# A change to a kernel

A Trainium2 kernel in raw Bass. Each change is traced through the code before it is run; then its result is given, and at the end why.

## The inputs

From the reference program:

~~~python
D_MODEL = 1024
BATCH = 1
SEQ = 256
DEPTH = 2
DEC_BATCH = 8
DEC_SEQ = 4
PAST_LEN = 1024
PAGE_SIZE = 128
HEAD_DIM = 64
LRU_WIDTH = D_MODEL // 2
LRU_BLOCKS = 8
LRU_BLOCK_W = LRU_WIDTH // LRU_BLOCKS
LRU_C = 8.0
CONV_W = 4
SWA_HEADS = (D_MODEL // 2) // HEAD_DIM
SWA_KV_HEADS = 2
SWA_GROUP = SWA_HEADS // SWA_KV_HEADS
SWA_WINDOW = 128
EVEN_MIX = LRU_WIDTH + SWA_HEADS * HEAD_DIM
DIL_WINDOWS = (128, 512, 2048)
DIL_RATES = (1, 4, 16)
N_DIL = 3
DIL_HEADS = 8
ODD_IN = N_DIL * 3 * DIL_HEADS * HEAD_DIM
ODD_MIX = DIL_HEADS * HEAD_DIM
BAND_BLOCK = 128
N_EXPERTS = 64
N_EXPERT_GROUPS = 8
TOPK_GROUPS = 4
TOP_K = 8
D_EXPERT = 256
D_SHARED = 256
ROUTED_SCALE = 2.5
MOE_BLOCK = 128
LN_EPS = 1e-5
DEEPNORM_ALPHA = (2 * DEPTH) ** 0.25
DEEPNORM_BETA = (8 * DEPTH) ** -0.25
N_EVEN = (DEPTH + 1) // 2
N_ODD = DEPTH // 2
kernel_name = 'hybrid_lru_swa_dilated_moe_step'
F32 = jnp.float32
~~~

The reference program's inputs, by name, type and shape:

~~~text
x_prompt: float32 [1, 256, 1024]
x_sample: float32 [8, 4, 1024]
state_lru_h: float32 [1, 8, 512]
state_lru_conv: float32 [1, 8, 3, 512]
cache_swa_kv: float32 [1, 8, 128, 2, 2, 64]
cache_dil1_kv: float32 [1, 8, 128, 2, 8, 64]
cache_dil2_kv: float32 [1, 8, 512, 2, 8, 64]
cache_dil3_kv: float32 [1, 8, 1024, 2, 8, 64]
w_in_even: float32 [1, 1024, 1792]
conv_w: float32 [1, 4, 512]
conv_b: float32 [1, 512]
w_rgate: float32 [1, 8, 64, 64]
b_rgate: float32 [1, 512]
w_igate: float32 [1, 8, 64, 64]
b_igate: float32 [1, 512]
lru_lambda: float32 [1, 512]
swa_sinks: float32 [1, 8]
w_out_even: float32 [1, 1024, 1024]
w_in_odd: float32 [1, 1024, 4608]
w_out_odd: float32 [1, 512, 1024]
ln1_g: float32 [2, 1024]
ln1_b: float32 [2, 1024]
ln2_g: float32 [2, 1024]
ln2_b: float32 [2, 1024]
w_router: float32 [2, 1024, 64]
router_bias: float32 [2, 64]
w_exp_gate: float32 [2, 64, 1024, 256]
w_exp_up: float32 [2, 64, 1024, 256]
w_exp_down: float32 [2, 64, 256, 1024]
w_sh_gate: float32 [2, 1024, 256]
w_sh_up: float32 [2, 1024, 256]
w_sh_down: float32 [2, 256, 1024]
~~~

## The kernel

This version passes the check below. Parts that the changes do not touch are left out, as marked.

~~~python
from contextlib import ExitStack
import numpy as np
import concourse.bass as bass
from concourse import mybir
F32 = mybir.dt.float32
I32 = mybir.dt.int32
BF16 = mybir.dt.bfloat16
ALU = mybir.AluOpType
ACT = mybir.ActivationFunctionType
AX = mybir.AxisListType
P = 128
D = 1024
NC = D // P
NPR, NSA = 256, 32
NT = NPR + NSA
NTP = 3 * P
NB, TS = 8, 4
ROWS = (P, P, NSA)
HD = 64
# ... lines 20 to 25 left out
RING = 4
# ... lines 27 to 40 left out
OLD = 7 * P
DEC_W = OLD + 3 * NSA
# ... lines 43 to 46 left out
def tables():
    slopes = 2.0 ** -(np.arange(1, NH + 1))
    row = np.arange(P)
    bb, h, t = row // 32, (row % 32) // TS, row % TS
# ... lines 51 to 69 left out
        same = (4 * g + bb)[:, None] == nb_[None, :]
# ... lines 71 to 80 left out
    before = (g8[None, :] < g8[:, None]).astype(np.float32).reshape(1, 64)
# ... lines 82 to 93 left out
class Chain:
    def __init__(self, eng, sem):
        self.eng, self.sem, self.n = eng, sem, 0
    def __call__(self, ins):
        self.n += 1
        ins.then_inc(self.sem, 1)
        self.eng.wait_ge(self.sem, self.n)
def slope8(h):
    return -8.0 * 2.0 ** -(h + 1)
def build(nc, a, o):
    ctx = ExitStack()
    with ctx:
# ... lines 106 to 111 left out
        ps = ctx.enter_context(nc.psum_tensor("ps", [P, 8, BANK], F32))
        ring = sb("ring", [P, RING, SLOT])
        x_tok = sb("x_tok", [P, 3, D])
        xT = sb("xT", [P, NC, NTP])
# ... lines 116 to 125 left out
        before = misc[:, iota0 + PASSES * CAP:iota0 + PASSES * CAP + 64]
# ... lines 127 to 142 left out
        EV, _ = cut([("xr", (LRU_TILES, XRW)), ("xc", (LRU_TILES, CW)), ("rg", (LRU_TILES, CW)),
# ... lines 144 to 148 left out
        OD, _ = cut([("qk", (2, 3, 4 * NT)), ("v", (3, 3, 512)), ("work", (5380,))])
# ... lines 150 to 152 left out
        MO, _ = cut([("x_rest2", (D,)), ("xg", (NC, P)), ("yb", (3, D // 2)), ("y_rest", (D,)),
# ... lines 154 to 171 left out
        s_ring = [[sem(f"s_ring_{layer}_{s}") for s in range(RING)] for layer in range(2)]
# ... lines 173 to 178 left out
        def slot_of(m):
            return m % RING
        def loaded(layer, m):
            return 16 * sum(n for k, n in n_dma[layer].items() if k % RING == m % RING and k <= m)
# ... lines 183 to 187 left out
        def wait_slot(eng, layer, m):
            eng.wait_ge(s_ring[layer][slot_of(m)], loaded(layer, m))
            return ring[:, slot_of(m), :]
        def free_slot(ins, layer, m):
            ins.then_inc(s_free[layer][slot_of(m)], 1)
# ... lines 193 to 209 left out
        def xt_copy(eng, copy, turn, hf, blocks=range(3)):
            for t in blocks:
                eng.wait_ge(s_tp, 2 * (turn * 3 + t) + hf + 1)
                m = ROWS[t]
                src = ps[:, hf, :].rearrange("p (c t) -> p c t", t=P)[:, :, 0:m]
                copy(xT[:, 4 * hf:4 * hf + 4, t * P:t * P + m], src).then_inc(s_tp_copied[hf], 1)
# ... lines 216 to 224 left out
        def col(t, k):
            return stats[0:ROWS[t], t, k:k + 1]
        def wait_residual(eng, turn, t):
            eng.wait_ge(s_ln, LN_ALL * turn + LN_B[turn % 2][t])
# ... lines 229 to 233 left out
        def ln_act(act, turn):
            act.activation(col(0, ROOT), col(0, EPS_COL), ACT.Sqrt)
            def root(t):
                act.wait_ge(s_ln, LN_ALL * turn + LN_S[turn % 2][t])
                m = ROWS[t]
                act.activation(ln_scratch[0:m], x_tok[0:m, t, :], ACT.Square, bias=col(t, MINUS_MEAN),
                               accum_out=col(t, SQUARES)).then_inc(s_rt_ln, 1)
                act.wait_ge(s_rt_ln, LN_ALL_ACT * turn + 2 * t + 1)
                act.activation(col(t, ROOT), col(t, SQUARES), ACT.Sqrt, bias=col(t, EPS_COL),
                               scale=1 / D).then_inc(s_rt_ln, 1)
# ... lines 244 to 349 left out
        def ev_proj_pe(pe, tiles):
            pe.wait_ge(s_tp_copied[0], 3)
            pe.wait_ge(s_tp_copied[1], 3)
            for k in tiles:
# ... lines 354 to 358 left out
                bank = 2 + k % 4
# ... lines 360 to 363 left out
                if k % 6 == 5 or k == 13:
                    pe.wait_ge(s_ep, k + 1)
                    pe.sem_inc(s_free[0][slot_of(m)], 1)
# ... lines 367 to 382 left out
        def ev_proj_dve(v):
# ... lines 384 to 395 left out
            for j in DVE_TILES:
# ... lines 397 to 399 left out
                v.tensor_copy(samp[:, :, CONVW - 1:SEQ_S],
                              ps[:, 2 + j, NPR:NT].rearrange("p (b s) -> p b s", s=TS)).then_inc(s_ep_copied[1], 1)
# ... lines 402 to 513 left out
        def ev_kvt_act(act):
            for n, (dst, bank) in enumerate((("vtok", 6), ("ktok", 7))):
                act.wait_ge(s_kvt, n + 1)
                act.activation(EV[dst][:, 0:2, :], ps[:, bank, 0:2 * P].rearrange("p (t n) -> p t n", n=P), ACT.Copy)
                act.activation(EV[dst][0:NSA, 2, :], ps[0:NSA, bank, 2 * P:3 * P], ACT.Copy).then_inc(s_kvt_copied, 1)
        s_s = sem("s_s")
# ... lines 520 to 529 left out
        s_ot = sem("s_ot")
# ... lines 531 to 541 left out
        def banks(first, width):
            return ps[:, first:first + 2, :].rearrange("p b n -> p (b n)")[:, 0:width]
        def prompt_pe(pe, c, between={}):
            L = c.layer
            def scores(n):
# ... lines 547 to 553 left out
                ins.then_inc(s_s, 1)
# ... lines 555 to 562 left out
            def values(n):
# ... lines 564 to 568 left out
                col = c.out_col(h)
# ... lines 570 to 574 left out
            def turn(qb):
                pe.wait_ge(s_oc, 2 * L + qb + 1)
                if qb:
                    pe.wait_ge(s_otc, 2 * L + qb)
                if L == 0:
                    pe.wait_ge(*((s_ptd_copied, 4), (s_so_copied, 1))[qb])
                for i in range(4):
                    ins = pe.transpose(ps[:, 7, i * P:(i + 1) * P], c.osb[:, i * P:(i + 1) * P], ident)
                ins.then_inc(s_ot, 1)
# ... lines 584 to 597 left out
        def prompt_dve(v, c, between={}):
# ... lines 599 to 601 left out
            def finish(qb):
# ... lines 603 to 610 left out
                if qb:
                    v.wait_ge(s_ot, 2 * L + qb)
# ... lines 613 to 623 left out
            for n in range(2 * NH):
                qb, h = divmod(n, NH)
                w = c.width(qb)
                v.wait_ge(s_s, 16 * L + n + 1)
                if n >= c.depth:
                    v.wait_ge(s_pt, 16 * L + n - c.depth + 1)
                v.scalar_tensor_tensor(out=c.s[:, n % c.depth, 0:w], in0=c.dist[qb], scalar=slope8(h),
                                       in1=c.scores(n, w), op0=ALU.mult, op1=ALU.add).then_inc(s_sp, 1)
# ... lines 632 to 645 left out
        def prompt_act(act, c, between={}):
# ... lines 647 to 653 left out
            def copy(n):
                w = c.width(n // NH)
                act.wait_ge(s_pt, 16 * L + n + 1)
                if n >= 2:
                    act.wait_ge(s_pv, 16 * L + n - 1)
                act.activation(c.pt[:, n % 2, 0:w], banks(4, w), ACT.Copy).then_inc(s_ptc, 1)
# ... lines 660 to 664 left out
            def turned(qb):
                act.wait_ge(s_ot, 2 * L + qb + 1)
# ... lines 667 to 688 left out
        def ev_dec_qz(eng_copy, v):
# ... lines 690 to 694 left out
            for s in range(2):
                rows = slice(HD * s, HD * s + HD)
# ... lines 697 to 703 left out
        def ev_dec_pe(pe):
# ... lines 705 to 712 left out
            def scores():
                pe.wait_ge(s_qz, 1)
                pe.wait_ge(s_kd_copied, 2)
                for g in range(2):
                    for bb in range(4):
                        b = 4 * g + bb
                        rows, at = slice(32 * bb, 32 * bb + 32), g * (P + NSA)
# ... lines 720 to 723 left out
            def turn():
                pe.wait_ge(s_sd_dve, 14)
                for g in range(2):
                    pe.transpose(ps[:, 7, 2 * g * P:(2 * g + 1) * P], EV["sd"][:, g, 0:P], ident)
                    ins = pe.transpose(ps[0:NSA, 7, (2 * g + 1) * P:(2 * g + 2) * P], EV["sd"][:, g, P:P + NSA], ident)
                ins.then_inc(s_ptd, 1)
            def values():
# ... lines 731 to 733 left out
                for b in range(NB):
                    out, bb = ps[:, 7, b * 32:b * 32 + 32], b % 4
# ... lines 736 to 747 left out
        def ev_dec_dve(v):
# ... lines 749 to 774 left out
            def outputs():
                v.wait_ge(s_od, 1)
                src = ps[:, 7, 0:256].rearrange("p (b h t) -> p b h t", h=NH, t=TS)
                for s in range(2):
                    rows = slice(HD * s, HD * s + HD)
                    for i in range(4):
                        dst = mixT[rows, 4 + i, NPR:NT].rearrange("p (b t) -> p b t", t=TS)
                        v.tensor_copy(dst, src[rows, :, 4 * s + i, :]).then_inc(s_mix[0], 1)
# ... lines 783 to 801 left out
        def out_proj_pe(pe):
# ... lines 803 to 816 left out
            for m in (3, 4):
                pe.sem_inc(s_free[0][slot_of(m)], 1)
# ... lines 819 to 883 left out
        def moe_shared_down_pe(pe, L):
# ... lines 885 to 904 left out
            pe.sem_inc(s_free[L][slot_of(SHARED[L])], 1)
# ... lines 906 to 956 left out
        def moe_pos_dve(v, L):
# ... lines 958 to 970 left out
            ch(v.tensor_scalar(sm[:, 7:8], sm[:, 7:8], float(NE // 4), float(NE // 4 - 1), ALU.mult, ALU.add))
            ch(v.tensor_copy(n_iter[:, :], sm[:, 7:8]))
            v.sem_inc(s_disp, 1)
        def moe_shared_dve(v, L):
            for j in range(2):
                v.wait_ge(s_sact, 2 * L + j + 1)
                v.tensor_tensor(MO["sh"][:, j, :], MO["shg"][:, j, :], ps[:, 6 + j, 0:NT], ALU.mult).then_inc(s_sh, 1)
# ... lines 978 to 981 left out
        def moe_act_head(act, L):
            act.wait_ge(s_sout, (OUT0, OUT1)[L])
            for t in range(3):
                rows = slice(0, ROWS[t])
                act.activation(by_chunk(xb[rows, part_at(t, 0)]), x_tok[rows, t, :].rearrange("t (f c) -> t c f", c=NC),
                               ACT.Copy).then_inc(s_xb, 1)
            act.activation(col(0, OFFSET), col(0, EPS_COL), ACT.Sigmoid)
# ... lines 989 to 993 left out
            for t in range(3):
                rows = slice(0, ROWS[t])
                act.wait_ge(s_pm[L], t + 1)
                act.activation(xb[rows, part_at(t, 1)], x_rest[t][rows], ACT.Copy).then_inc(s_xb, 1)
            act.activation(xb[NSA:2 * NSA, 6], x_rest[2][0:NSA], ACT.Copy).then_inc(s_xb, 1)
            for j in range(2):
                act.wait_ge(s_sgu, 2 * L + j + 1)
                act.activation(MO["shg"][:, j, :], ps[:, 4 + j, 0:NT], ACT.Silu).then_inc(s_sact, 1)
            for t in range(3):
                act.wait_ge(s_pm[L], 3 + t + 1)
                out, rows = (xb[:, 3 * t + 2], P) if t < 2 else (xb[2 * NSA:3 * NSA, 6], NSA)
                act.activation(out, x_rest[t][0:rows], ACT.Copy).then_inc(s_xb, 1)
        def moe_pairs_pool(pool, L):
            for part in range(2):
                for t in range(3):
                    rows = slice(0, ROWS[t])
                    pool.wait_ge(s_xb, 10 * L + (t + 1, (4, 5, 7)[t])[part])
                    src = by_chunk(x_rest[t][rows]) if part else x_tok[rows, t, :].rearrange("t (f c) -> t c f", c=NC)
                    pool.tensor_tensor(by_chunk(x_rest[t][rows]), src, by_chunk(xb[rows, part_at(t, part)]),
# ... lines 1013 to 1054 left out
        def up_pe(pe, L, n, q, it):
            pe.wait_ge(s_xg[L], 2 * n + 2)
            pe.wait_ge(s_pgtc[L], 2 * n + 2)
            for u in range(2):
                s = slot_of(EXP0[L] + 2 * q + u)
                pe.wait_ge(s_ring[L][s], static_dma[L][s] + (it + 1) * 32)
            for c in range(NC):
                for u in range(2):
                    w = ring[:, slot_of(EXP0[L] + 2 * q + u), 0:4096].rearrange("p (g c n) -> p c g n", g=2, c=NC)
# ... lines 1064 to 1071 left out
        def down_pe(pe, L, n, q, it, last=False):
            pe.wait_ge(s_ring_dn[L][q], (it + 1) * 32)
            for hf in range(2):
                if not last:
                    pe.wait_ge(s_xg[L], 2 * (n + 1) + hf + 1)
                for j in range(2):
                    for u in range(2):
                        w = ring[:, slot_of(EXP0[L] + 2 * q + u), 4096:6144].rearrange("p (j n) -> p j n", j=2)
# ... lines 1080 to 1082 left out
        def scatter_pe(pe, L, n, q, last=False):
# ... lines 1084 to 1092 left out
            for part in range(3):
                for d in range(4):
                    ins = pe.matmul(ps[32 * d:32 * d + 32, ACC_SAMPLES, 0:256], pgt[:, q, 2 * P:NT],
# ... lines 1096 to 1098 left out
        def over_pairs(eng, L, first, step, last):
            more = iterations(eng)
            first(0, 0, 0)
            with eng.Fori(0, more) as i:
# ... lines 1103 to 1165 left out
        def moe_pairs_dve(v, L):
            v.wait_ge(s_disp, L + 1)
            def turned(n, q):
# ... lines 1169 to 1171 left out
                v.tensor_copy(pgt[:, q, 2 * P:NT], ps[:, WORK, 2 * (P + 6):2 * (P + 6) + NSA]).then_inc(s_pgtc[L], 1)
# ... lines 1173 to 1177 left out
                for u in range(2):
                    rows = slice(64 * u, 64 * u + 64)
                    v.tensor_reduce(MO["own_gate"][rows, q:q + 1],
                                    MO["gsum"].rearrange("p (k u) -> p u k", u=2)[rows, u, :], AX.X,
                                    ALU.add).then_inc(s_own[L], 1)
# ... lines 1183 to 1208 left out
        s_op = sem("s_op")
        s_op_copied = [sem("s_op_copied_act"), sem("s_op_copied_dve")]
        s_kst = [sem("s_kst_0"), sem("s_kst_1")]
        s_dp = sem("s_dp")
        s_w1 = sem("s_w1")
        s_qz1 = sem("s_qz1")
# ... lines 1215 to 1227 left out
        W = OD["work"]
        gbf = gb[:, :, :].rearrange("p a n -> p (a n)")
        kst = W[:, 0:2304].rearrange("p (b g t n) -> p b g t n", b=2, g=3, t=3)
        p_s, p_pt = (W[:, 2304 + 1536 * x:3840 + 1536 * x].rearrange("p (b n) -> p b n", b=2) for x in range(2))
# ... lines 1232 to 1248 stand in the diff
                return g1c[b % 4]
            at = ck * D if ck < 4 else 4 * D + (ck - 5) * D
            return ring[:, slot_of(6 + b), at:at + D]
        OD_ITEMS = []
        for i in range(4):
            turns = [("k", i - 1, n) for n in range(3)] if i > 1 else []
            for n in range(6):
                OD_ITEMS.append(("qk", i, n))
                if turns and n % 2 == 0:
                    OD_ITEMS.append(turns.pop(0))
            if i == 0:
                for n in range(8):
                    OD_ITEMS.append(("v", n, 0))
                    if n % 3 == 0:
                        OD_ITEMS.append(("k", 0, n // 3))
                OD_ITEMS.append(("v", 8, 0))
        OD_ITEMS += [("k", 3, n) for n in range(3)]
        at_item = {x: n for n, x in enumerate(OD_ITEMS)}
        LAST_QK = at_item["qk", 3, 5]
# ... lines 1268 to 1271 left out
        def item_copied(eng, n):
            eng.wait_ge(s_op_copied[n % 2], n // 2 + 1)
        def items_copied(eng, n):
            item_copied(eng, n)
            item_copied(eng, n - 1)
        def od_stage_pe(pe):
# ... lines 1278 to 1288 left out
            for n, (kind, a_, b_) in enumerate(OD_ITEMS):
                if n >= 2:
                    item_copied(pe, n - 2)
                bank = 2 + n % 2
                if kind == "qk":
                    m = (0, 3, 4, 5)[a_]
                    w = wait_slot(pe, 1, m).rearrange("p (c n) -> p c n", c=NC)
                    for c in range(NC):
                        ins = pe.matmul(ps[:, bank, 0:NT], w[:, c, b_ * P:(b_ + 1) * P], xT[:, c, 0:NT], start=c == 0,
                                        stop=c == NC - 1)
                elif kind == "v" and a_ < 8:
                    quarter, t = divmod(a_, 2)
                    w = wait_slot(pe, 1, 1 + quarter // 2).rearrange("p (c n) -> p c n", c=NC)
                    for c in range(NC):
                        ins = pe.matmul(ps[:, bank, 0:384], xT[:, c, t * P:(t + 1) * P],
                                        w[:, c, 384 * (quarter % 2):384 * (quarter % 2) + 384], start=c == 0,
                                        stop=c == NC - 1)
                elif kind == "v":
                    for c in range(NC):
                        for d in range(4):
                            w = ring[:, slot_of(1 + d // 2), :].rearrange("p (c n) -> p c n", c=NC)
                            ins = pe.matmul(ps[32 * d:32 * d + 32, bank, 0:384], xT[:, c, 2 * P:NT],
                                            w[:, c, 384 * (d % 2):384 * (d % 2) + 384], start=c == 0, stop=c == NC - 1)
                else:
                    items_copied(pe, at_item["qk", a_, 5])
                    if b_ < 2:
                        for u in range(4 if b_ == 0 else 2):
                            g, t = 2 * b_ + u // 2, u % 2
                            ins = pe.transpose(ps[:, bank, u * P:(u + 1) * P], OD["k"][:, g, a_, t * P:(t + 1) * P],
                                               ident)
                    else:
                        for g in range(3):
                            ins = pe.transpose(ps[0:NSA, bank, g * P:(g + 1) * P], OD["k"][:, g, a_, 2 * P:NT], ident)
                ins.then_inc(s_op, 1)
                for last, slots in ((("qk", 0, 5), (0,)), (("v", 8, 0), (1, 2)), (("qk", 1, 5), (3,)),
                                    (("qk", 2, 5), (4,)), (("qk", 3, 5), (5,))):
                    if (kind, a_, b_) == last:
                        pe.wait_ge(s_op, n + 1)
                        for m in slots:
                            pe.sem_inc(s_free[1][slot_of(m)], 1)
                if n == PROMPT_START:
                    scores(0)
# ... lines 1331 to 1340 stand in the diff
                if n % 2 == parity:
                    bank = 2 + n % 2
                    eng.wait_ge(s_op, n + 1)
                    if kind == "qk":
                        ins = copy(OD["qk"][:, b_ % 2, b_ // 2, a_ * NT:(a_ + 1) * NT], ps[:, bank, 0:NT])
                    elif kind == "v" and a_ < 8:
                        quarter, t = divmod(a_, 2)
                        ins = copy(od_v[:, t, 384 * quarter:384 * quarter + 384], ps[:, bank, 0:384])
                    elif kind == "v":
                        for d in range(4):
                            ins = copy(od_v[0:NSA, 2, 384 * d:384 * d + 384], ps[32 * d:32 * d + 32, bank, 0:384])
                    else:
                        if a_ >= 2:
                            eng.wait_ge(s_kst[a_ % 2], 16 * 6)
                        if b_ == 0:
                            ins = copy(kst[:, a_ % 2, 0:2, 0:2, :],
                                       ps[:, bank, :].rearrange("p (g t n) -> p g t n", g=2, t=2))
                        elif b_ == 1:
                            ins = copy(kst[:, a_ % 2, 2, 0:2, :], ps[:, bank, 0:2 * P].rearrange("p (t n) -> p t n", t=2))
                        else:
                            ins = copy(kst[0:NSA, a_ % 2, :, 2, :],
                                       ps[0:NSA, bank, 0:3 * P].rearrange("p (g n) -> p g n", g=3))
                    ins.then_inc(s_op_copied[parity], 1)
                if n == PROMPT_START:
                    start()
# ... lines 1366 to 1372 stand in the diff
                v.wait_ge(s_dp, 16)
                statistics(0)
            def pause(n):
# ... lines 1376 to 1381 left out
        def od_stage_act(act):
            exps, copy, turned = odd_prompt_act(act)
            def pause(n):
                copy(n)
# ... lines 1386 to 1396 left out
        def odd_prompt_pe(pe):
            def scores(n):
                i, qb, s = unit(n)
                rows, nk = slice(HD * s, HD * s + HD), P * (qb + 1)
                if n % 4 == 0:
                    items_copied(pe, at_item["qk", i, 5])
                if n >= 2:
                    pe.wait_ge(s_ptc, 16 + n - 1)
                for g in range(3):
                    ins = pe.matmul(unit_scores(n)[:, g * nk:(g + 1) * nk], OD["q"][rows, g, i, qb * P:(qb + 1) * P],
                                    OD["k"][rows, g, i, 0:nk], start=True, stop=True)
                ins.then_inc(s_s, 1)
# ... lines 1409 to 1413 left out
            def values(n):
# ... lines 1415 to 1417 left out
                if n == 0:
                    items_copied(pe, at_item["v", 8, 0])
# ... lines 1420 to 1422 left out
                for u in range(units):
                    g, kb = divmod(u, qb + 1)
                    ins = pe.matmul(ps[:, 6 + block % 2, HD * s:HD * s + HD], p_pt[:, n % 2, u * P:(u + 1) * P],
                                    OD["v"][:, kb, g, (2 * i + s) * HD:(2 * i + s + 1) * HD], start=u == 0,
                                    stop=u == units - 1)
                ins.then_inc(s_pv, 1)
            def turn(block):
                pe.wait_ge(s_oc, 2 + block + 1)
                pe.transpose(ps[:, 6 + block % 2, P:2 * P], p_osb[:, block % 2, :], ident).then_inc(s_ot, 1)
            return scores, weights_t, values, turn
        def odd_prompt_dve(v):
            def statistics(n):
# ... lines 1435 to 1437 left out
                v.wait_ge(s_s, 16 + n + 1)
                if n >= 2:
                    v.wait_ge(s_pt, 16 + n - 1)
                v.scalar_tensor_tensor(out=p_s[:, n % 2, 0:w], in0=p_dist[qb], scalar=slope8(h), in1=unit_scores(n),
                                       op0=ALU.mult, op1=ALU.add).then_inc(s_sp, 1)
# ... lines 1443 to 1446 left out
            def normalise(block):
# ... lines 1448 to 1452 left out
                if block >= 2:
                    v.wait_ge(s_ot, 2 + block - 1)
# ... lines 1455 to 1458 left out
        def odd_prompt_act(act):
# ... lines 1460 to 1464 left out
            def copy(n):
                w = 3 * P * (unit(n)[1] + 1)
                act.wait_ge(s_pt, 16 + n + 1)
                if n >= 2:
                    act.wait_ge(s_pv, 16 + n - 1)
                act.activation(p_pt[:, n % 2, 0:w], unit_scores(n), ACT.Copy).then_inc(s_ptc, 1)
            def turned(block):
                i, qb = divmod(block, 2)
# ... lines 1473 to 1500 stand in the diff
                        pe.wait_ge(s_g1[bb], 16)
                    if g and bb == 0:
                        pe.wait_ge(s_k1[ck // 2], 16 * (8 if ck < 6 else 4))
# ... lines 1504 to 1520 stand in the diff
                            ins = pe.matmul(ps[32 * bb:32 * bb + 32, bank, col:col + P],
                                            qz1[:, gg, i, 32 * b:32 * b + 32], kt1[:, ck % 2, bb, i, :],
# ... lines 1523 to 1536 stand in the diff
                    turn(1, 0)
# ... lines 1538 to 1544 stand in the diff
                    pe.wait_ge(s_p1c, 2)
                    pe.wait_ge(s_mix[1], 2)
                for ck in range(7):
                    pe.transpose(flat[:, ck * P:(ck + 1) * P], s1[:, ck * P:(ck + 1) * P], ident)
                for gg in range(3):
                    ins = pe.transpose(flat[0:NSA, (7 + gg) * P:(8 + gg) * P], s1[:, OLD + gg * NSA:OLD + (gg + 1) * NSA],
# ... lines 1551 to 1556 left out
                for ck in range(7):
                    for bb in range(4):
                        pe.matmul(ps[32 * bb:32 * bb + 32, 7, :], pt1[:, ck, 32 * bb:32 * bb + 32],
                                  chunk_of(4 * g + bb, ck)[:, 512:1024], start=ck == 0, stop=False)
                for gg in range(3):
                    ins = pe.matmul(ps[:, 7, :], pt1[0:NSA, 7 + gg, :], OD["v"][0:NSA, 2, gg, :], start=False,
                                    stop=gg == 2)
                ins.then_inc(s_o1, 1)
# ... lines 1565 to 1571 stand in the diff
            od_out_pe(pe, 1, (3,)).then_inc(s_f, 1)
            pe.wait_ge(s_mix[1], 4)
            od_samples_pe(pe).then_inc(s_f, 1)
            pe.wait_ge(s_f, 6 + 3)
            pe.sem_inc(s_free[1][slot_of(14)], 1)
        def od_out_pe(pe, t, blocks):
            rows = ROWS[t]
            for j in blocks:
                w = w_out[j] if j < 3 else ring[:, slot_of(14), 0:D]
                for x in range(2):
                    ins = pe.matmul(ps[0:rows, 2 * t + x, :], mixT[:, j, t * P:t * P + rows],
                                    w[:, x * BANK:(x + 1) * BANK], start=j == 0, stop=j == 3)
            return ins
        def od_samples_pe(pe):
            for j in range(4):
                w = w_out[j] if j < 3 else ring[:, slot_of(14), 0:D]
                for d in range(4):
                    ins = pe.matmul(ps[32 * d:32 * d + 32, ACC_SAMPLES, 0:256], mixT[:, j, 2 * P:NT],
                                    w[:, 256 * d:256 * d + 256], start=j == 0, stop=j == 3)
            return ins
        def outputs_t(pe, g):
# ... lines 1593 to 1604 stand in the diff
                v.wait_ge(s_ot1, g + 1)
                for s in range(2):
                    rows = slice(HD * s, HD * s + HD)
                    dst = mixT[rows, 0:4, NPR + 16 * g:NPR + 16 * g + 16].rearrange("p i (b t) -> p i b t", t=TS)
# ... lines 1609 to 1615 stand in the diff
                steps = 8 * g
                def step(ins):
                    nonlocal steps
# ... lines 1619 to 1621 left out
                v.wait_ge(s_sd1, 8 * g + 8)
                v.wait_ge(s_dd1, 16 * (g + 1))
                if g:
# ... lines 1625 to 1631 stand in the diff
                    od_dec_keys(v, v.tensor_copy, 1, 1, 0)
                v.wait_ge(s_ex1, g + 1)
                step(v.reciprocal(c(3), c(2)))
# ... lines 1635 to 1638 left out
                step(v.tensor_reduce(o_own, o_all.rearrange("p (h d) -> p d h", h=NH), AX.X, ALU.add))
                for s in range(2):
                    step(v.tensor_scalar(o_twice[:, s * HD:(s + 1) * HD], o_own, c(3), None, ALU.mult))
            outputs_copy(1)
# ... lines 1643 to 1649 stand in the diff
                    od_dec_keys(act, copy, 0, 1, 0)
                act.wait_ge(s_sm1, 8 * g + 3)
                act.activation(s1, s1, ACT.Exp, bias=c(1), scale=SCALE, accum_out=c(2)).then_inc(s_ex1, 1)
# ... lines 1653 to 1671 left out
        def _(sp):
            def load(layer, m, parts):
                n = reads_before(layer, m)
                if n:
                    sp.wait_ge(s_free[layer][slot_of(m)], n)
                for dst, src in parts:
                    sp.dma_start(dst, src).then_inc(s_ring[layer][slot_of(m)], 16)
            def rows8(w):
                return w.rearrange("(p c) n -> p c n", c=NC)
            def in_cols(w, m, total):
                n = min(768, total - 768 * m)
                dst = ring[:, slot_of(m), 0:NC * n].rearrange("p (c n) -> p c n", c=NC)
# ... lines 1684 to 1688 left out
            def expert(L, i, u, first=False):
                q, s = u // 2, slot_of(EXP0[L] + u)
# ... lines 1691 to 1697 left out
                for dst, src in (gate, up):
                    sp.dma_start(dst, src).then_inc(s_ring[L][s], 16)
# ... lines 1700 to 1720 left out
            def gain_bias(turn, g, b):
# ... lines 1722 to 1725 left out
                sp.dma_start(gb[:, 0, :], g.rearrange("(a n) -> a n", a=1).broadcast_to([P, D])).then_inc(s_gb, 16)
                sp.dma_start(gb[:, 1, :], b.rearrange("(a n) -> a n", a=1).broadcast_to([P, D])).then_inc(s_gb, 16)
# ... lines 1728 to 1746 left out
            for kind, w in enumerate((a["w_rgate"][0], a["w_igate"][0])):
                for s in range(2):
                    rows = slice(HD * s, HD * s + HD)
                    sp.dma_start(EV["wg"][rows, kind:8:2, rows],
# ... lines 1751 to 1758 left out
            def out_even(hf):
                w = a["w_out_even"][0]
                s = slot_of(3 + hf)
# ... lines 1762 to 1770 left out
            load(0, 5, glu(slot_of(5), a["w_sh_gate"][0], a["w_sh_up"][0], a["w_sh_down"][0]))
# ... lines 1772 to 1793 left out
                d3 = a["cache_dil3_kv"][0, b].rearrange("(s r) a h d -> s r (a h d)", r=16)
                return d3[32 * (ck - 5):32 * (ck - 4), 0:TS, :]
            for b in range(4):
# ... lines 1797 to 1807 stand in the diff
            for j in range(3):
                sp.dma_start(w_out[j], a["w_out_odd"][0, j * P:(j + 1) * P, :]).then_inc(s_w1, 16)
            for ck in range(7):
                for bb in range(4):
                    sp.wait_ge(s_kt, 4 * ck + bb + 1)
                    sp.dma_start(chunk_of(4 + bb, ck)[:, 0:512], rows_of(4 + bb, ck)[..., 0:512]).then_inc(s_k1[ck // 2], 16)
            sp.wait_ge(s_sm1, 1)
            sp.dma_start(dd1, a["c_odd"][1]).then_inc(s_dd1, 16)
            for bb in range(4):
                b, s = 4 + bb, slot_of(6 + bb)
                sp.wait_ge(s_free[1][s], reads_before(1, 6 + b))
                d2 = a["cache_dil2_kv"][0, b].rearrange("(k p) a h d -> p k (a h d)", p=P)
                sp.dma_start(ring[:, s, 0:4 * D].rearrange("p (k n) -> p k n", k=4)[:, :, 512:1024],
# ... lines 1821 to 1823 left out
            load(1, 14, [(ring[:, slot_of(14), 0:D], a["w_out_odd"][0, 3 * P:4 * P, :])])
            load(1, 15, glu(slot_of(15), a["w_sh_gate"][1], a["w_sh_up"][1], a["w_sh_down"][1]))
# ... lines 1826 to 1842 left out
        def _(pool):
            pool.memset(EV["wg"], 0.0).then_inc(s_wg0, 1)
            def shift(dst, src, w, rows=range(NB)):
                for b in rows:
                    pool.dma_start(dst[0, b, 0:w - TS].rearrange("k a h d -> k (a h d)"),
                                   src[0, b, TS:w].rearrange("k a h d -> k (a h d)")).then_inc(s_copy, 16)
            names = (("swa_kv_sample", "cache_swa_kv", P), ("dil1_kv_sample", "cache_dil1_kv", WIN[0]),
                     ("dil2_kv_sample", "cache_dil2_kv", WIN[1]), ("dil3_kv_sample", "cache_dil3_kv", WIN[2]))
            pool.wait_ge(s_ring[0][slot_of(4)], loaded(0, 4))
            shift(o[names[3][0]], a[names[3][1]], names[3][2], range(4))
# ... lines 1853 to 1869 left out
            pool.wait_ge(s_ring[1][slot_of(3)], loaded(1, 3))
            shift(o[names[3][0]], a[names[3][1]], names[3][2], range(4, NB))
            for i in range(4):
                if i == 1:
                    item_copied(pool, at_item["v", 8, 0])
                    item_copied(pool, at_item["v", 7, 0])
                    for g in range(3):
                        o_p, o_s = o[f"dil{g + 1}_kv_prompt"], o[f"dil{g + 1}_kv_sample"]
                        t0 = 1 if g == 0 else 0
                        store(o_p[0, 0, :, 1].rearrange("(t p) h d -> p t (h d)", p=P), OD["v"][:, t0:2, g, :])
# ... lines 1880 to 1885 stand in the diff
                    o_p, o_s = o[f"dil{g + 1}_kv_prompt"], o[f"dil{g + 1}_kv_sample"]
                    t0 = 1 if g == 0 else 0
                    pool.dma_start(o_p[0, 0, :, 0].rearrange("(t p) h d -> p t (h d)", p=P)[:, :, i * P:(i + 1) * P],
                                   kst[:, i % 2, g, t0:2, :]).then_inc(s_kst[i % 2], 16)
# ... lines 1890 to 1897 stand in the diff
        @block.scalar
        def _(act):
            st = EV["st_in"]
# ... lines 1901 to 1905 left out
            copy = lambda dst, src: act.activation(dst, src, ACT.Copy)
            xt_copy(act, copy, 0, 0)
# ... lines 1908 to 1925 left out
        def _(v):
# ... lines 1927 to 1931 left out
            v.memset(xT[:, :, NT:NTP], 0.0).then_inc(s_pad, 1)
# ... lines 1933 to 1941 left out
            ch(v.tensor_reduce(EV["sink"][:, 24:25], EV["sink"][:, 2 * NH:3 * NH], AX.X, ALU.add))
            prompt_dve(v, even, ev_dec_dve(v))
            ln_dve(v, 0)
            for L in range(2):
                moe_route_dve(v, L)
                moe_shared_dve(v, L)
                moe_pos_dve(v, L)
                moe_pairs_dve(v, L)
# ... lines 1950 to 1956 stand in the diff
        @block.tensor
        def _(pe):
            pe.wait_ge(s_const, 36)
# ... lines 1960 to 1970 left out
            for L in range(2):
# ... lines 1972 to 1977 left out
                if L == 0:
                    xt_pe(pe, 2)
                    od_stage_pe(pe)
                    od_dec_pe(pe)
# ... lines 1982 to 2013 left out
~~~

## The check

Each version is built for the chip and then run in the instruction-level simulator with its race detector on. The run must end, and the outputs must be finite and agree with the reference within bounds. A version can fail by a data race, a semaphore race, a deadlock, NaN or inf, wrong values, a read of memory that it has not written, or a refusal by the build. The simulator fills memory that was never written with NaN and refuses most reads of bytes that still belong to an earlier tile. The race detector takes semaphore waits and drains, with what follows from them, as order. Queue order serves between TensorE's matmuls and transposes, except in the row-tile case below; on another engine it does not order a compute instruction's write after an earlier compute instruction's read, whatever the distance. It also counts as data races, when nothing orders them, two engines on one PSUM bank and 32-partition quadrant, reads included; two matmuls from different row tiles of one tiling mode into one bank and quadrant; and two Pool instructions in which different Q7 cores both read or both write the same 16 partitions, the cores being counted from each operand's start partition. A wait on an engine's compute instruction covers its earlier compute instructions. Most reads of SBUF or PSUM bytes last written under another tensor's name are refused, padding included.

## Change 1, to the kernel above

~~~diff
--- before.py
+++ after.py
@@ -1232,17 +1232,17 @@
         p_dist = (gbf[:, 0:3 * P], gbf[:, 3 * P:9 * P])
         p_osb = gbf[:, 9 * P:11 * P].rearrange("p (b n) -> p b n", b=2)
         mx1, nb1, den1, rin1 = (gbf[:, 11 * P + 16 * k:11 * P + 16 * k + 16] for k in range(4))
-        qz1 = W[:, 0:3072].rearrange("p (g i r) -> p g i r", g=3, i=4)
-        kns = W[:, 3072:3456].rearrange("p (g i n) -> p g i n", g=3, i=4)
-        sm1 = W[:, 3456:3472]
+        xflat = xT[:, :, :].rearrange("p c t -> p (c t)")
+        qz1 = xflat.rearrange("p (g i r) -> p g i r", g=3, i=4)
+        kns = W[:, 0:384].rearrange("p (g i n) -> p g i n", g=3, i=4)
+        sm1 = W[:, 4480:4496]
         QK = OD["qk"].rearrange("p a g n -> p (a g n)")
         kt1 = QK[:, 0:4096].rearrange("p (f b i n) -> p f b i n", f=2, b=4, i=4)
         pt1 = QK[:, 4096:5376].rearrange("p (k r) -> p k r", k=10)
         dd1 = QK[:, 5376:5376 + DEC_W]
         w_out = [OD["v"].rearrange("p t g n -> p (t g n)")[:, j * D:(j + 1) * D] for j in range(3)]
         o_all, o_own, o_twice = W[:, 4608:5120], W[:, 5120:5184], W[:, 5184:5312]
-        xflat = xT[:, :, :].rearrange("p c t -> p (c t)")
-        g1c = [xflat[:, 0:D], xflat[:, D:2 * D], xflat[:, 2 * D:3 * D], W[:, 3584:3584 + D]]
+        g1c = [W[:, 384 + b * D:384 + (b + 1) * D] for b in range(4)]
         s1 = mixT[:, 4:8, :].rearrange("p j t -> p (j t)")[:, 0:DEC_W]
         def chunk_of(b, ck):
             if ck == 4:
@@ -1331,10 +1331,13 @@
                 if n in PAUSES:
                     pause(PAUSES[n])
             pause(14)
+            od_dec_turn(pe, 0, 0)
             pause(15)
+            od_dec_turn(pe, 0, 1, (0, 1))
             values(15)
+            od_dec_turn(pe, 0, 1, (2, 3))
             turn(7)
-            items_copied(pe, len(OD_ITEMS) - 1)
+            pe.wait_ge(s_qz1, 26)
             pe.wait_ge(s_otc, 2 + 8)
         def od_items_copy(eng, copy, parity, start, pause):
             for n, (kind, a_, b_) in enumerate(OD_ITEMS):
@@ -1366,7 +1369,9 @@
                 if n in PAUSES:
                     pause(PAUSES[n])
             pause(14)
+            od_dec_keys(eng, copy, parity, 0, 0)
             pause(15)
+            od_dec_keys(eng, copy, parity, 0, 1)
         def od_stage_dve(v):
             statistics, normalise = odd_prompt_dve(v)
             def start():
@@ -1473,28 +1478,29 @@
                 act.wait_ge(s_ot, 2 + block + 1)
                 act.activation(mixT[:, i, qb * P:(qb + 1) * P], ps[:, 6 + block % 2, P:2 * P], ACT.Copy).then_inc(s_otc, 1)
             return exps, copy, turned
-        def od_dec_prepare(v):
-            v.wait_ge(s_ot, 2 + 8)
-            for b in range(2):
-                v.wait_ge(s_kst[b], 16 * 12)
-            ch = Chain(v, s_qz1)
-            ch(v.memset(qz1, 0.0))
+        def od_dec_prepare(pool):
+            pool.wait_ge(s_op, LAST_QK + 1)
+            pool.memset(xflat, 0.0).then_inc(s_qz1, 1)
+            pool.wait_ge(s_qz1, 1)
+            for n in (LAST_QK, LAST_QK - 1, LAST_QK - 2):
+                item_copied(pool, n)
             q8 = qz1.rearrange("p g i (b h t) -> p g i h b t", h=NH, t=TS)
             for g in range(3):
                 for i in range(4):
                     src = OD["q"][:, g, i, NPR:NT].rearrange("p (b t) -> p b t", t=TS)
                     for s in range(2):
                         rows = slice(HD * s, HD * s + HD)
-                        v.tensor_copy(q8[rows, g, i, 2 * i + s], src[rows]).then_inc(s_qz1, 1)
-            v.tensor_copy(kns, OD["k"][:, :, :, NPR:NT]).then_inc(s_qz1, 1)
-            v.wait_ge(s_qz1, 26)
+                        pool.tensor_copy(q8[rows, g, i, 2 * i + s], src[rows]).then_inc(s_qz1, 1)
+            pool.wait_ge(s_qz1, 25)
+            pool.wait_ge(s_kst[0], 16 * 12)
+            pool.tensor_copy(kns, OD["k"][:, :, :, NPR:NT]).then_inc(s_qz1, 1)
         def kt_copied(n):
             return s_kt_copied[n % 2], n // 2 + 1
-        def od_dec_pe(pe):
-            pe.wait_ge(s_qz1, 26)
-            def turn(g, ck):
-                for bb in range(4):
+        def od_dec_turn(pe, g, ck, bbs=range(4)):
+                for bb in bbs:
                     n = 28 * g + 4 * ck + bb
+                    if n < 2:
+                        items_copied(pe, len(OD_ITEMS) - 1)
                     if g == 0 and ck == 0:
                         wait_slot(pe, 1, 6 + bb)
                     if g == 0 and ck == 4:
@@ -1504,17 +1510,18 @@
                     if n >= 2:
                         pe.wait_ge(*kt_copied(n - 2))
                     for i in range(4):
-                        ins = pe.transpose(ps[:, n % 2, i * P:(i + 1) * P],
+                        ins = pe.transpose(ps[:, 2 + n % 2, i * P:(i + 1) * P],
                                            chunk_of(4 * g + bb, ck)[:, i * P:(i + 1) * P], ident)
                     ins.then_inc(s_kt, 1)
-            turn(0, 0)
+        def od_dec_pe(pe):
+            turn = lambda g, ck: od_dec_turn(pe, g, ck)
             for g in range(2):
                 def scores(ck):
                     pe.wait_ge(*kt_copied(28 * g + 4 * ck + 2))
                     pe.wait_ge(*kt_copied(28 * g + 4 * ck + 3))
                     if ck == 0 and g:
                         pe.wait_ge(s_sm1, 1)
-                    bank, col, gg = (2, ck * P, 1) if ck < 4 else (3, (ck - 4) * P, 0 if ck == 4 else 2)
+                    bank, col, gg = (0, ck * P, 1) if ck < 4 else (1, (ck - 4) * P, 0 if ck == 4 else 2)
                     for i in range(4):
                         for bb in range(4):
                             b = 4 * g + bb
@@ -1523,14 +1530,14 @@
                                             start=i == 0, stop=i == 3)
                     ins.then_inc(s_sd1, 1)
                 for ck in range(7):
-                    if ck < 6:
+                    if ck < 6 and (g or ck):
                         turn(g, ck + 1)
                     scores(ck)
                     if g and ck == 0:
                         outputs_t(pe, 0)
                 for gg in range(3):
                     for i in range(4):
-                        ins = pe.matmul(ps[:, 3, 384 + 32 * gg:416 + 32 * gg], qz1[:, gg, i, P * g:P * g + P],
+                        ins = pe.matmul(ps[:, 1, 384 + 32 * gg:416 + 32 * gg], qz1[:, gg, i, P * g:P * g + P],
                                         kns[:, gg, i, :], start=i == 0, stop=i == 3)
                 ins.then_inc(s_sd1, 1)
                 if g == 0:
@@ -1538,7 +1545,7 @@
                 else:
                     pe.wait_ge(s_w1, 16 * 3)
                     pe.wait_ge(s_otc, 2 + 8)
-                    od_out_pe(pe, 0, range(3))
+                    od_out_pe(pe, 1, range(3))
                 pe.wait_ge(s_ex1, g + 1)
                 flat = ps[:, 4:7, :].rearrange("p b n -> p (b n)")
                 if g:
@@ -1565,7 +1572,7 @@
                 pe.wait_ge(s_o1, g + 1)
                 for bb in range(4):
                     pe.sem_inc(s_free[1][slot_of(6 + 4 * g + bb)], 1)
-            od_out_pe(pe, 1, range(3))
+            od_out_pe(pe, 0, range(3))
             outputs_t(pe, 1)
             wait_slot(pe, 1, 14)
             od_out_pe(pe, 0, (3,)).then_inc(s_f, 1)
@@ -1593,12 +1600,15 @@
             pe.wait_ge(s_sm1, 8 * g + 8)
             pe.transpose(ps[:, 4, 0:P], o_twice, ident).then_inc(s_ot1, 1)
         def od_dec_keys(eng, copy, parity, g, ck):
+            if g == 0 and ck == 0:
+                eng.wait_ge(s_qz1, 26)
+                eng.wait_ge(s_s, 32)
             for bb in range(parity, 4, 2):
                 n = 28 * g + 4 * ck + bb
                 eng.wait_ge(s_kt, n + 1)
                 if g or ck >= 2:
                     eng.wait_ge(s_sd1, 8 * g + max(ck - 1, 0))
-                copy(kt1[:, ck % 2, bb], ps[:, n % 2, :].rearrange("p (i n) -> p i n", i=4)).then_inc(
+                copy(kt1[:, ck % 2, bb], ps[:, 2 + n % 2, :].rearrange("p (i n) -> p i n", i=4)).then_inc(
                     s_kt_copied[parity], 1)
         def od_dec_dve(v):
             def outputs_copy(g):
@@ -1609,7 +1619,7 @@
                     src = ps[rows, 4, 0:P].rearrange("p (b i s t) -> p s i b t", b=4, i=4, s=2)[:, s]
                     v.tensor_copy(dst, src).then_inc(s_mix[1], 1)
             for g in range(2):
-                for ck in range(g, 7):
+                for ck in range(1 if g else 2, 7):
                     od_dec_keys(v, v.tensor_copy, 1, g, ck)
                     if g and ck == 1:
                         outputs_copy(0)
@@ -1625,7 +1635,7 @@
                     v.wait_ge(s_p1, 1)
                 c = lambda k: sm1[:, 4 * g + k:4 * g + k + 1]
                 step(v.scalar_tensor_tensor(out=s1, in0=dd1, scalar=row_slope,
-                                            in1=banks(2, DEC_W), op0=ALU.mult, op1=ALU.add))
+                                            in1=banks(0, DEC_W), op0=ALU.mult, op1=ALU.add))
                 step(v.tensor_reduce(c(0), s1, AX.X, ALU.max))
                 step(v.tensor_scalar(c(1), c(0), -SCALE, None, ALU.mult))
                 if g == 0:
@@ -1643,7 +1653,7 @@
         def od_dec_act(act):
             copy = lambda dst, src: act.activation(dst, src, ACT.Copy)
             for g in range(2):
-                for ck in range(g, 7):
+                for ck in range(1 if g else 2, 7):
                     od_dec_keys(act, copy, 0, g, ck)
                 c = lambda k: sm1[:, 4 * g + k:4 * g + k + 1]
                 if g == 0:
@@ -1797,11 +1807,11 @@
                 d2 = a["cache_dil2_kv"][0, b].rearrange("(k p) a h d -> p k (a h d)", p=P)
                 parts = [(ring[:, slot_of(6 + b), 0:4 * D].rearrange("p (k n) -> p k n", k=4), d2)]
                 load(1, 6 + b, parts + [(chunk_of(b, ck), rows_of(b, ck)) for ck in (5, 6)])
-            sp.wait_ge(s_op, LAST_QK + 1)
+            sp.wait_ge(s_ot, 2 + 8)
+            sp.wait_ge(s_kst[1], 16 * 12)
             for b in range(4):
-                if b == 3:
-                    sp.wait_ge(s_qz1, 26)
                 sp.dma_start(chunk_of(b, 4), rows_of(b, 4)).then_inc(s_g1[b], 16)
+            sp.wait_ge(s_qz1, 26)
             sp.dma_start(dd1, a["c_odd"][0]).then_inc(s_dd1, 16)
             gain_bias(2, a["ln1_g"][1], a["ln1_b"][1])
             sp.wait_ge(s_sout, OUT1)
@@ -1880,6 +1890,10 @@
                         store(o_s[0, :, WIN[g] - TS:WIN[g], 1].rearrange("b t h d -> b t (h d)"), OD["v"][0:NSA, 2, g, :])
                     for dst, src, w in names[:2]:
                         shift(o[dst], a[src], w)
+                if i == 2:
+                    shift(o[names[2][0]], a[names[2][1]], names[2][2])
+                if i == 3:
+                    od_dec_prepare(pool)
                 for part in range(3):
                     item_copied(pool, at_item["k", i, part])
                 for g in range(3):
@@ -1890,8 +1904,6 @@
                     pool.dma_start(o_s[0, :, WIN[g] - TS:WIN[g], 0].rearrange("b t h d -> b t (h d)")[:, :, i * P:(i + 1) * P],
                                    kst[0:NSA, i % 2, g, 2, :]).then_inc(s_kst[i % 2], 16)
             assert 16 * n == OUT1
-            pool.wait_ge(s_ring[1][slot_of(9)], loaded(1, 9))
-            shift(o[names[2][0]], a[names[2][1]], names[2][2])
             moe_pairs_pool(pool, 1)
             pool.wait_ge(s_sout, OUT1)
             pool.wait_ge(s_copy, 16 * 4 * NB)
@@ -1950,7 +1962,6 @@
                 ln_dve(v, 2 * L + 1)
                 if L == 0:
                     od_stage_dve(v)
-                    od_dec_prepare(v)
                     od_dec_dve(v)
                     v.memset(xT[:, :, NT:NTP], 0.0).then_inc(s_pad, 1)
                     ln_dve(v, 2)
~~~

### Trace

1. Hunks, in order.
- Views: `qz1` moves from W to `xflat` (xT, 8*384 = 3072 columns), `kns` to W[0:384], `sm1` to W[4480:4496], and all four `g1c` to W[384:4480].
- `od_stage_pe`: dec transposes are woven around `pause(15)` and `values(15)`. The final wait becomes `s_qz1` 26.
- `od_items_copy`: `od_dec_keys` for (0,0) and (0,1) are added.
- `od_dec_prepare` moves from Vector to Pool, with new waits.
- `od_dec_turn` is split out. Transposes use banks 2,3 and scores banks 0,1, and `banks(0, DEC_W)` follows.
- `od_out_pe` swaps t=0 and t=1.
- `od_dec_keys` gains waits on `s_qz1` 26 and `s_s` 32. The g=0 loops start at ck=2.
- SP waits on `s_ot` 10 and `s_kst[1]` 192. Pool shifts dil2 at i=2 and prepares at i=3.

2. Item numbering. i=0 gives 6 qk, 8 v, 3 k and v8, so 18. i=1 adds 6, i=2 adds 9, i=3 adds 9, and the tail adds 3: 45 items. The i=3 run is qk0, k, qk1, qk2, k, qk3, qk4, k, qk5, so LAST_QK = 41. Items 42 to 44 are the k items of i=3.

3. Does the Pool memset overwrite xT while it is needed? Printed readers are qk and v matmuls; item 41 is the last, and `pool.wait_ge(s_op, LAST_QK + 1)` covers it and earlier PE work. Earlier xT writers on ACT and DVE precede those matmuls. The DVE pad memset precedes DVE's copy of item 39, on which PE waits before item 41. Closed for the memset.

4. Do the Pool copies read finished q? The q of i=3 are qk 0, 2 and 4, all at or below item 41. `item_copied` on 41, 40 and 39 covers both parities: item 41 needs `s_op_copied[1]` 21, item 40 needs `s_op_copied[0]` 21. Each counter is fed by one engine. The k slices are also in those items, so the `kns` source is complete.

5. Do Pool's cores collide? The memset has core 4 on partitions 64-79. A copy with `rows` 64:128 has core 0 there, counted from its start. `pool.wait_ge(s_qz1, 1)` stands between them. The 24 copies use the same core for the same partitions throughout. The `kns` copy starts at 0 and again puts core 4 on 64-79, after `pool.wait_ge(s_qz1, 25)` = 1 + 24. The GPSIMD page of the Trainium skill asks for just such a semaphore wait between different cores' accesses. The total is 26, as every waiter expects. All operands are SBUF fp32, so PSUM is not involved.

6. Does `kns` at W[0:384] hit a live `kst[0]` (W[0:1152])? Its last use is i=2. Six DMAs each at i=0 and i=2 give 192, and `pool.wait_ge(s_kst[0], 16 * 12)` closes it. The i=3 staging uses `kst[1]`, W[1152:2304].

7. Does g1c[0] at W[384:1408] race with `kst[0]`, on which SP does not wait directly? Pool waits on `s_kst[0]` 192 inside `od_dec_prepare`, before issuing the i=3 DMAs that bring `s_kst[1]` to 192. SP's wait on `s_kst[1]` therefore carries that order. The rest of `g1c` covers `kst[1]`, `p_s` (2304:3840) and `p_pt` up to 4480. `s_ot` 10 is PE's turn(7), after values(15) and all weight transposes. The chunks end at 384 + 4096 = 4480 and `sm1` at 4496, below `o_all` at 4608. No overlap.

8. Early transposes. After `pause(14)`, n=0 calls `items_copied` on 44, freeing banks 2 and 3 from items, then writes bank 2; n=1 writes bank 3. n=2 waits on `kt_copied(0)`. The ACT and DVE copies of n=0 and n=1 follow their own `pause(14)`. Ring chunks need slots 6 to 9, loaded before SP's new wait. Could the copying engines read an unfinished bank? They wait on `s_kt` n+1 each time.

9. Does kt1 (QK[0:4096]) overwrite live q or k? q ends at 3456. Prompt scores finish at `s_s` 32; Pool's reads finish at `s_qz1` 26; PE's k transposes precede the `s_kt` increment. Writes by the other copying engine are ordered through PE's `items_copied`. All three classes of reader are closed. dd1 at QK[5376:6368] is loaded after both `s_ot` 10 and `s_qz1` 26.

10. Is there a cycle? ACT and DVE stop at `s_qz1` 26 before `pause(15)`. Pool needs items up to 41 and the i=2 DMAs, all before that point. Items 42 and 43 wait only on i=1 DMAs. PE's n=4 and n=5 need copies from the (0,0) keys, already issued; n=6 needs n=4's copy, made after `pause(15)`, and n=6 comes after `values(15)`. `copy(15)` needs `s_pv` 30, i.e. values(13). The bodies of the pauses are left out; the printed lines show no wait going round. If an ACT pause held turned(7) it would matter, but that cannot be read here.

11. The main loop. g=0, ck=0 skips turn(0,1), done early; scores(0) waits on copies 2 and 3. ck=1 issues n=8 to 11 after copies 6 to 9. Keys (0,2) wait on `s_sd1` 1, so reuse of kt1 half 0 follows scores(0). A middle trip: ck=3 issues n=16 to 19, whose keys wait on `s_sd1` 3, scores(2). At the end, scores(6) for g=1 waits on copies 54 and 55. Keys (1,0) keep their own calls, and g=1 still starts at 1.

12. PSUM. Scores in banks 0,1 follow `s_otc` 10 and the end of the prompt units. The definition of `unit_scores` is not printed, but its consumers for units 14 and 15 precede values(15), which PE waited out. g=1 scores wait on `s_sm1` 1, the DVE read of `banks(0, 992)`. Own scores end at column 512 + 480 = 992. ACT copies from bank 2 and DVE from bank 3, so the two never share one. `od_out_pe(pe, 1, ...)` writes banks 2,3 after copies 54 and 55; t=0 writes banks 0,1 only after `s_ex1` 2. Each bank's group still starts at j=0 and ends at j=3.

13. Late reuse. The Vector pad memset of xT follows `s_sd1` 16, past the last qz1 read. The gb reload follows turn(7), which needed `normalise(7)` through `s_oc`. w_out still follows `s_sout` OUT1. The dil2 shift still adds its 8 DMAs to `s_copy`, on rows disjoint from the tail stores. MO's overlap with W is not printed in full.

14. Weighing. No fault follows from the printed lines. The riskiest new access is the g1c[0] load over `kst[0]`, closed by Pool's `pool.wait_ge(s_kst[0], 16 * 12)` ahead of the DMAs that feed SP's `s_kst[1]` wait. What remains is the unseen pause bodies and bank map. The forecast is that the version will pass.

Verdict before the run: it passes the check (chance of passing: 82 in 100).

### Result

The version passed the check. It also gave the right result on a Trainium2 chip.

## Why change 1 passed

A near version failed with a data race:

~~~text
RaceCondition: Serialization hazard (Pool instruction with Q7 core 0 reading SBUF partitions 64-79 then Pool instruction with Q7 core 4 reading SBUF partitions 64-79): the earlier instruction is Pool instruction #405 and engine Pool is only synchronized with Pool instructions through #381 when the current instruction issues; two Q7 cores both reading, or both writing, the same 16 SBUF partitions at the same time can corrupt data and hang the Pool engine (seen on trn2 hardware). Make the Pool engine wait for the earlier instruction's completion before it issues the current one.
Earlier instruction:
[cut]
~~~

From that version to this one:

~~~diff
--- before.py
+++ after.py
@@ -1492,4 +1492,5 @@
                         rows = slice(HD * s, HD * s + HD)
                         pool.tensor_copy(q8[rows, g, i, 2 * i + s], src[rows]).then_inc(s_qz1, 1)
+            pool.wait_ge(s_qz1, 25)
             pool.wait_ge(s_kst[0], 16 * 12)
             pool.tensor_copy(kns, OD["k"][:, :, :, NPR:NT]).then_inc(s_qz1, 1)
@@ -1545,5 +1546,5 @@
                     pe.wait_ge(s_w1, 16 * 3)
                     pe.wait_ge(s_otc, 2 + 8)
-                    od_out_pe(pe, 0, range(3))
+                    od_out_pe(pe, 1, range(3))
                 pe.wait_ge(s_ex1, g + 1)
                 flat = ps[:, 4:7, :].rearrange("p b n -> p (b n)")
@@ -1572,5 +1573,5 @@
                 for bb in range(4):
                     pe.sem_inc(s_free[1][slot_of(6 + 4 * g + bb)], 1)
-            od_out_pe(pe, 1, range(3))
+            od_out_pe(pe, 0, range(3))
             outputs_t(pe, 1)
             wait_slot(pe, 1, 14)
~~~

The change moves `od_dec_prepare` to Pool, and it could most easily have broken inside that function. The copies with `rows` 64:128 start at partition 64, so Q7 core 0 serves partitions 64-79. The `kns` copy starts at partition 0, so core 4 serves them. Both only read `OD["qk"]` there and write different tensors, so no data dependency asks for an order.

`pool.wait_ge(s_qz1, 25)` supplies it: one memset plus 3 * 4 * 2 = 24 copies make 25 increments, all complete before the `kns` copy issues.

The near version lacks that line and keeps only `pool.wait_ge(s_kst[0], 16 * 12)`, which follows DMAs and not Pool's copies. The other two hunks swap two `od_out_pe` calls on TensorE and touch no Pool instruction. Its message reports core 0 and then core 4 reading partitions 64-79, with Pool #405 not waited for. The printed part of the message does not name the operands: #405 is likely the last `q8` copy on rows 64:128, and the later instruction the `kns` copy. Synchronization through #381 fits the earlier `pool.wait_ge(s_qz1, 1)` after the memset, likewise a likely reading.

The deciding rule, that two cores must not both read the same 16 partitions in two Pool instructions without a wait or an explicit drain between them, comes from the message and the stated check. The message says it was seen on trn2 hardware; the near version on a chip is not run.

The trace in hindsight. The forecast was right. Step 5 decided it: it counts cores from each operand's start and closes the `kns` copy with the wait on 25.

Step 1 is false in "The final wait becomes `s_qz1` 26": that wait replaces `items_copied`, and `pe.wait_ge(s_otc, 2 + 8)` still stands last in `od_stage_pe`.

Step 5 is false where the page "asks for just such a semaphore wait between different cores' accesses": the GPSIMD page asks it for a read of partitions a different core wrote; read against read comes from the message and the check.

Step 8 is false in "slots 6 to 9": these are load numbers; with `RING = 4` they sit in slots 2, 3, 0 and 1.

Steps 10 (pause bodies), 12 (`unit_scores`) and 13 (MO over W) rested partly on left-out lines. The pass shows no deadlock or reported race there.

To carry over. When copies move to Pool, work out each operand's Q7 cores from its start partition, and check that a completion wait or an explicit drain separates two instructions in which different cores read, or write, the same 16 partitions, even when they only share a source.
